# Start-up reordering: first-norm transposes and panel 0 high/low split interleaved with the first attention projection

A Trainium2 kernel in raw Bass, reviewed for correctness before it was run.

## The reference

~~~python
import math
import jax, jax.numpy as jnp
from jax import lax
import numpy as np
D_MODEL = 1024
BATCH = 1
SEQ = 512
DEPTH = 2
N_MIXERS = 2
RMS_EPS = 1e-6
NEG_INF = -1e30
A_HEADS = 16
A_KV_HEADS = 4
A_HEAD_DIM = D_MODEL // A_HEADS
A_WINDOW = 128
A_BLOCK = 128
A_IN = (A_HEADS + 2 * A_KV_HEADS) * A_HEAD_DIM
B_HEADS = 8
B_HEAD_DIM = D_MODEL // B_HEADS
B_CONV = 4
B_CHUNK = 64
B_IN = 4 * D_MODEL + 4 * B_HEADS
N_GROUPS = 4
EXPERTS_PER_GROUP = 8
N_EXPERTS = N_GROUPS * EXPERTS_PER_GROUP
TOP_K = 2
D_EXPERT = D_MODEL // 4
kernel_name = "hybrid_swa_gdn_hmoe_encoder"
def rmsnorm(x, g):
    xf = x.astype(jnp.float32)
    y = xf * lax.rsqrt(jnp.mean(xf * xf, axis=-1, keepdims=True) + RMS_EPS) * g.astype(jnp.float32)
    return y.astype(x.dtype)
def l2norm(x):
    return x * lax.rsqrt(jnp.sum(x * x, axis=-1, keepdims=True) + RMS_EPS)
def alibi_slopes(n_heads):
    return np.array([2.0 ** (-8.0 * (h + 1) / n_heads) for h in range(n_heads)], np.float32)
def windowed_attention(h, w_in, q_gain, k_gain, sink, w_out):
    B, S, _ = h.shape
    H, G, dh, BLK = A_HEADS, A_KV_HEADS, A_HEAD_DIM, A_BLOCK
    R = H // G
    nb = S // BLK
    proj = h @ w_in
    q, k, v = jnp.split(proj, [H * dh, (H + G) * dh], axis=-1)
    q = rmsnorm(q.reshape(B, S, H, dh), q_gain)
    k = rmsnorm(k.reshape(B, S, G, dh), k_gain)
    v = v.reshape(B, S, G, dh)
    qb = q.reshape(B, nb, BLK, G, R, dh)
    pad = ((0, 0), (BLK, BLK), (0, 0), (0, 0))
    kp = jnp.pad(k, pad).reshape(B, nb + 2, BLK, G, dh)
    vp = jnp.pad(v, pad).reshape(B, nb + 2, BLK, G, dh)
    kw = jnp.concatenate([kp[:, :-2], kp[:, 1:-1], kp[:, 2:]], axis=2)
    vw = jnp.concatenate([vp[:, :-2], vp[:, 1:-1], vp[:, 2:]], axis=2)
    scores = jnp.einsum('bnqgrd,bnkgd->bngrqk', qb, kw,
                        preferred_element_type=jnp.float32) * (dh ** -0.5)
    qi = np.arange(BLK)
    kj = np.arange(3 * BLK)
    dist = np.abs(BLK + qi[:, None] - kj[None, :]).astype(np.float32)
    s_abs = (np.arange(nb)[:, None] - 1) * BLK + kj[None, :]
    mask = (dist <= A_WINDOW)[None] & ((s_abs >= 0) & (s_abs < S))[:, None, :]
    slopes = alibi_slopes(H).reshape(G, R)
    alibi = -slopes[:, :, None, None] * dist[None, None]
    scores = jnp.where(mask[None, :, None, None], scores + alibi[None, None], NEG_INF)
    sink_b = sink.astype(jnp.float32).reshape(1, 1, G, R, 1, 1)
    m = jnp.maximum(jnp.max(scores, axis=-1, keepdims=True), sink_b)
    p = jnp.exp(scores - m)
    attn = p / (jnp.sum(p, axis=-1, keepdims=True) + jnp.exp(sink_b - m))
    out = jnp.einsum('bngrqk,bnkgd->bnqgrd', attn.astype(vw.dtype), vw)
    return out.reshape(B, S, H * dh) @ w_out
def short_conv(u, w):
    K, C = w.shape
    return lax.conv_general_dilated(u, w[:, None, :].astype(u.dtype), window_strides=(1,),
                                    padding=[(K // 2, K - 1 - K // 2)],
                                    dimension_numbers=('NWC', 'WIO', 'NWC'),
                                    feature_group_count=C)
def gated_delta_chunked(q, k, v, g, beta):
    B, H, S, dk = q.shape
    dv = v.shape[-1]
    C = B_CHUNK
    nc = S // C
    q = q * (dk ** -0.5)
    q, k, v = (t.reshape(B, H, nc, C, t.shape[-1]) for t in (q, k, v))
    g = g.reshape(B, H, nc, C)
    beta = beta.reshape(B, H, nc, C)
    gc = jnp.cumsum(g, axis=-1)
    tril = jnp.tril(jnp.ones((C, C), bool))
    strict = jnp.tril(jnp.ones((C, C), bool), -1)
    diff = gc[..., :, None] - gc[..., None, :]
    decay = jnp.where(tril, jnp.exp(jnp.where(tril, diff, 0.0)), 0.0)
    kb = k * beta[..., None]
    L = jnp.where(strict, jnp.einsum('bhnid,bhnjd->bhnij', kb, k) * decay, 0.0)
    a_mat = L + jnp.eye(C, dtype=L.dtype)
    rhs = jnp.concatenate([v * beta[..., None], kb * jnp.exp(gc)[..., None]], axis=-1)
    sol = lax.linalg.triangular_solve(a_mat, rhs, left_side=True, lower=True, unit_diagonal=True)
    u, w = sol[..., :dv], sol[..., dv:]
    intra = jnp.where(tril, jnp.einsum('bhnid,bhnjd->bhnij', q, k) * decay, 0.0)
    q_dec = q * jnp.exp(gc)[..., None]
    k_dec = k * jnp.exp(gc[..., -1:] - gc)[..., None]
    chunk_decay = jnp.exp(gc[..., -1])
    def step(state, xs):
        q_i, k_i, u_i, w_i, a_i, d_i = xs
        v_new = u_i - jnp.einsum('bhck,bhkv->bhcv', w_i, state)
        o_i = jnp.einsum('bhck,bhkv->bhcv', q_i, state) + jnp.einsum('bhcs,bhsv->bhcv', a_i, v_new)
        state = state * d_i[..., None, None] + jnp.einsum('bhck,bhcv->bhkv', k_i, v_new)
        return state, o_i
    xs = tuple(jnp.moveaxis(t, 2, 0) for t in (q_dec, k_dec, u, w, intra, chunk_decay))
    state0 = jnp.zeros((B, H, dk, dv), jnp.float32)
    _, o = lax.scan(step, state0, xs)
    return jnp.moveaxis(o, 0, 2).reshape(B, H, S, dv)
def gated_deltanet(h, w_in, conv_w, a_log, dt_bias, o_gain, w_out):
    B, S, D = h.shape
    H, dk = B_HEADS, B_HEAD_DIM
    proj = h @ w_in
    qkv, z, a, b = jnp.split(proj, [3 * D, 4 * D, 4 * D + 2 * H], axis=-1)
    qkv = jax.nn.silu(short_conv(qkv, conv_w))
    q, k, v = jnp.split(qkv, 3, axis=-1)
    def heads(t):
        return t.reshape(B, S, H, dk).transpose(0, 2, 1, 3).astype(jnp.float32)
    q, k, v = l2norm(heads(q)), l2norm(heads(k)), heads(v)
    a = a.astype(jnp.float32).reshape(B, S, 2, H).transpose(2, 0, 3, 1)
    b = b.astype(jnp.float32).reshape(B, S, 2, H).transpose(2, 0, 3, 1)
    A = jnp.exp(a_log.astype(jnp.float32))[:, None, :, None]
    g = -A * jax.nn.softplus(a + dt_bias.astype(jnp.float32)[:, None, :, None])
    beta = jax.nn.sigmoid(b)
    o_fwd = gated_delta_chunked(q, k, v, g[0], beta[0])
    def flip(t):
        return jnp.flip(t, axis=2)
    o_bwd = flip(gated_delta_chunked(flip(q), flip(k), flip(v), flip(g[1]), flip(beta[1])))
    o = (o_fwd + o_bwd).transpose(0, 2, 1, 3)
    o = rmsnorm(o, o_gain) * jax.nn.silu(z.reshape(B, S, H, dk).astype(jnp.float32))
    return o.reshape(B, S, D).astype(h.dtype) @ w_out
def hierarchical_moe(h, w_group, b_group, w_expert, b_expert, w_gate, w_up, w_down):
    B, S, D = h.shape
    t = h.reshape(B * S, D)
    g_logits = (t @ w_group).astype(jnp.float32) + b_group.astype(jnp.float32)
    g_prob, g_idx = lax.top_k(jax.nn.softmax(g_logits, axis=-1), 1)
    e_logits = ((t @ w_expert).astype(jnp.float32) + b_expert.astype(jnp.float32)
                ).reshape(-1, N_GROUPS, EXPERTS_PER_GROUP)
    e_sel = jnp.take_along_axis(e_logits, g_idx[:, :, None], axis=1)[:, 0]
    e_prob, e_idx = lax.top_k(jax.nn.softmax(e_sel, axis=-1), TOP_K)
    gate = g_prob * e_prob / jnp.sum(e_prob, axis=-1, keepdims=True)
    expert_id = g_idx * EXPERTS_PER_GROUP + e_idx
    combine = jnp.sum(jax.nn.one_hot(expert_id, N_EXPERTS, dtype=jnp.float32) * gate[..., None], axis=1)
    hid = jax.nn.silu(jnp.einsum('td,edf->tef', t, w_gate)) * jnp.einsum('td,edf->tef', t, w_up)
    hid = hid * combine[..., None].astype(hid.dtype)
    return jnp.einsum('tef,efd->td', hid, w_down).reshape(B, S, D)
def setup_inputs(seed: int = 0) -> dict:
    key = jax.random.key(seed)
    ks = jax.random.split(key, 24)
    n_a = (DEPTH + 1) // 2
    n_b = DEPTH // 2
    f32 = jnp.float32
    def nrm(k, shape, fan_in):
        return jax.random.normal(k, shape, f32) * fan_in ** -0.5
    def gain(k, shape):
        return 1.0 + 0.02 * jax.random.normal(k, shape, f32)
    dt = jnp.exp(jax.random.uniform(ks[12], (n_b, 2, B_HEADS), f32, math.log(1e-3), math.log(1e-1)))
    return {
        "x": jax.random.normal(ks[0], (BATCH, SEQ, D_MODEL), f32),
        "norm_mix": gain(ks[1], (DEPTH, D_MODEL)),
        "norm_ffn": gain(ks[2], (DEPTH, D_MODEL)),
        "attn_w_in": nrm(ks[3], (n_a, D_MODEL, A_IN), D_MODEL),
        "attn_q_gain": gain(ks[4], (n_a, A_HEAD_DIM)),
        "attn_k_gain": gain(ks[5], (n_a, A_HEAD_DIM)),
        "attn_sink": 0.5 * jax.random.normal(ks[6], (n_a, A_HEADS), f32),
        "attn_w_out": nrm(ks[7], (n_a, A_HEADS * A_HEAD_DIM, D_MODEL), A_HEADS * A_HEAD_DIM),
        "gdn_w_in": nrm(ks[8], (n_b, D_MODEL, B_IN), D_MODEL),
        "gdn_conv": nrm(ks[9], (n_b, B_CONV, 3 * D_MODEL), B_CONV),
        "gdn_a_log": jnp.log(jax.random.uniform(ks[10], (n_b, 2, B_HEADS), f32, 1.0, 16.0)),
        "gdn_dt_bias": dt + jnp.log(-jnp.expm1(-dt)),
        "gdn_o_gain": gain(ks[11], (n_b, B_HEAD_DIM)),
        "gdn_w_out": nrm(ks[13], (n_b, D_MODEL, D_MODEL), D_MODEL),
        "moe_w_group": nrm(ks[14], (DEPTH, D_MODEL, N_GROUPS), D_MODEL),
        "moe_b_group": 0.01 * jax.random.normal(ks[15], (DEPTH, N_GROUPS), f32),
        "moe_w_expert": nrm(ks[16], (DEPTH, D_MODEL, N_EXPERTS), D_MODEL),
        "moe_b_expert": 0.01 * jax.random.normal(ks[17], (DEPTH, N_EXPERTS), f32),
        "moe_w_gate": nrm(ks[18], (DEPTH, N_EXPERTS, D_MODEL, D_EXPERT), D_MODEL),
        "moe_w_up": nrm(ks[19], (DEPTH, N_EXPERTS, D_MODEL, D_EXPERT), D_MODEL),
        "moe_w_down": nrm(ks[20], (DEPTH, N_EXPERTS, D_EXPERT, D_MODEL), D_EXPERT),
    }
def reference(x, norm_mix, norm_ffn, attn_w_in, attn_q_gain, attn_k_gain, attn_sink, attn_w_out,
              gdn_w_in, gdn_conv, gdn_a_log, gdn_dt_bias, gdn_o_gain, gdn_w_out,
              moe_w_group, moe_b_group, moe_w_expert, moe_b_expert, moe_w_gate, moe_w_up, moe_w_down):
    for i in range(DEPTH):
        h = rmsnorm(x, norm_mix[i])
        j = i // N_MIXERS
        if i % N_MIXERS == 0:
            x = x + windowed_attention(h, attn_w_in[j], attn_q_gain[j], attn_k_gain[j],
                                       attn_sink[j], attn_w_out[j])
        else:
            x = x + gated_deltanet(h, gdn_w_in[j], gdn_conv[j], gdn_a_log[j], gdn_dt_bias[j],
                                   gdn_o_gain[j], gdn_w_out[j])
        h = rmsnorm(x, norm_ffn[i])
        x = x + hierarchical_moe(h, moe_w_group[i], moe_b_group[i], moe_w_expert[i], moe_b_expert[i],
                                 moe_w_gate[i], moe_w_up[i], moe_w_down[i])
    return x
_drawn_inputs = setup_inputs
def setup_inputs(seed=0):
    import zlib
    import numpy as np
    out = dict(_drawn_inputs(seed))
    spreads = {}
    factors = {'attn_k_gain': 2.669, 'gdn_o_gain': 2.962, 'moe_b_group': 2.872, 'attn_sink': 3.303}
    for name, (base, spread) in spreads.items():
        noise = np.random.default_rng([zlib.crc32(name.encode()), seed]).standard_normal(out[name].shape)
        drawn = base * np.exp(spread * noise) if base else spread * noise
        out[name] = __import__('jax').numpy.asarray(drawn.astype(out[name].dtype))
    for name, factor in factors.items():
        out[name] = (out[name] * factor).astype(out[name].dtype)
    return out
~~~

## The kernel before

This version passed the check below.

Parts that the change does not touch are left out, as marked.

~~~python
import numpy as np
import concourse.bass as bass
from concourse import mybir
from concourse.alu_op_type import AluOpType as ALU
from contextlib import ExitStack
F32 = mybir.dt.float32
F32R = mybir.dt.float32r
I32 = mybir.dt.int32
ACT = mybir.ActivationFunctionType
AX = mybir.AxisListType.X
P = 128
D = 1024
SEQ = 512
TT = SEQ // P
KC = D // P
EPS = 1e-6
PANEL = 512
A_HEADS, A_KV, A_DH = 16, 4, 64
A_IN = (A_HEADS + 2 * A_KV) * A_DH
BAND = 3 * P
SCORES = 12
FAR = 1e32
B_HEADS, B_DK = 8, 128
B_IN = 4 * D + 4 * B_HEADS
GROUPS, PER_GROUP = 4, 8
EXPERTS = GROUPS * PER_GROUP
F = D // 4
FC = F // P
SLOTS = 64
HALF = D // 2
PASSES = -(-SEQ // SLOTS)
ROWS = PASSES * SLOTS
NOBODY = 60000
RING = 3
AHEAD = 4
SLOT = (2 * KC * F) + FC * D
REPEL = -1e30
def build(nc, ap, out):
    ctx = ExitStack()
    with ctx:
        def sb(name, shape, dt=F32):
            return ctx.enter_context(nc.sbuf_tensor(name, shape, dt))
        def sem(name):
            return ctx.enter_context(nc.semaphore(name))
        def dram(name, shape):
            return nc.dram_tensor(name, shape, F32, kind="Internal").ap()
# ... lines 47 to 49 left out
        SHARED = (("ht", [P, KC, SEQ]), ("gain", [P, 2, D]), ("ring", [P, RING, SLOT]), ("arena", [P, 18432]))
        with ExitStack() as scope:
            ht, gain, ring, arena = [scope.enter_context(nc.sbuf_tensor(n, shape, F32)) for n, shape in SHARED]
# ... lines 53 to 62 left out
        bank = [ctx.enter_context(nc.psum_tensor(f"bank{i}", [P, PANEL], F32)) for i in range(8)]
# ... lines 64 to 81 left out
        GU_SLOTS, DN_SLOTS = 6, 7
# ... lines 83 to 86 left out
        PANELS_A = 5
        PAIR = 2 * KC * PANEL
        flat_ring = [v[:, :, :].rearrange("p r n -> p (r n)") for v in (ring, ring_r)]
        Q_AT = 17408 - 4096
        gain2 = arena[:, 17408:18432]
        SPLIT = (0, 1, 3, 4)
# ... lines 93 to 113 left out
        GB = PANELS_A
        PANELS = list(range(GB + 10))
        LOW_BY = {n: "pool" if GB < n < GB + 7 else "dve" for n in PANELS}
        def low_count(n):
            return 4 * sum(1 for m in PANELS if m < n and LOW_BY[m] == LOW_BY[n])
        def split_high(act, n, quarters=range(4)):
            for q in quarters:
                if q == 0:
                    act.wait_ge(panel_full[n % 2], 16 * (n // 2 + 1))
                c = slice(2 * q, 2 * q + 2)
                act.copy(panel(n, True, True)[:, c, :], panel(n)[:, c, :]).then_inc(panel_high, 1)
        def split_low(eng, n, quarters=range(4)):
            for q in quarters:
                eng.wait_ge(panel_high, 4 * PANELS.index(n) + q + 1)
# ... lines 128 to 151 left out
        GU = 2 * KC * F
        ARENA_SLOT = 8960
        DN = FC * D
# ... lines 155 to 161 left out
        GU_LATE, DN_LATE = 3, 2
        GU_OF = [e % GU_SLOTS for e in range(EXPERTS - 1)] + [GU_LATE]
        DN_OF = [e % DN_SLOTS for e in range(EXPERTS)]
# ... lines 165 to 173 left out
        CONSTS_IN, GDN_CONSTS_IN = 16 * 13, 16 * 25
        x_in = [sem(f"rows_in{t}") for t in range(TT)]
        gain_in = [sem("gain_mix_in"), sem("gain_ffn_in")]
        consts = sem("consts")
        ln = {n: sem(f"norm_{n}") for n in ("squared", "mean", "root", "rows")}
        tp = {n: sem(f"turn_{n}") for n in ("turned", "act", "dve")}
        TPN = [0, 2, 3, 5]
# ... lines 181 to 193 left out
        def square_rows(act, t):
            act.activation(hn[:, t, :], x[:, t, :], ACT.Square,
                           accum_out=norm_s[:, 0, t:t + 1]).then_inc(ln["squared"], 1)
        def norm_root(pool, k, t):
            pool.wait_ge(ln["mean"], TT * k + t + 1)
            pool.tensor_tensor(norm_s[:, 2, t:t + 1], norm_s[:, 1, t:t + 1], mhalf[:, 0:1],
                               ALU.pow).then_inc(ln["root"], 1)
        gains = [gain[:, 0, :], gain[:, 1, :], gain2, gain[:, 0, :]]
        def norm_dve(dve, k, t):
            if t == 0:
                dve.wait_ge(gain_in[k % 2], 16 * (1 + k // 2))
            dve.wait_ge(ln["squared"], TT * k + t + 1)
            dve.tensor_scalar(norm_s[:, 1, t:t + 1], norm_s[:, 0, t:t + 1], 1.0 / D, EPS,
                              ALU.mult, ALU.add).then_inc(ln["mean"], 1)
            dve.wait_ge(ln["root"], TT * k + t + 1)
            dve.scalar_tensor_tensor(out=hn[:, t, :], in0=x[:, t, :], scalar=norm_s[:, 2, t:t + 1],
                                     in1=gains[k], op0=ALU.mult, op1=ALU.mult
                                     ).then_inc(ln["rows"], 1)
        def turn_pe(pe, k, t):
            for half in range(2):
                if t >= 2:
# ... lines 215 to 218 left out
                last.then_inc(tp["turned"], 1)
        def turn_act(act, k, t):
            if k in SPLIT:
                for half in range(2):
# ... lines 223 to 228 left out
            act.copy(ht[:, 0:4, t * P:(t + 1) * P],
                     bank[4 + (2 * t) % 4][:, :].rearrange("p (c n) -> p c n", c=4)
                     ).then_inc(tp["act"], 1)
        def turn_dve(dve, k, t):
            if k in SPLIT:
                dve.wait_ge(tp["act"], TT * k + t + 1)
# ... lines 235 to 248 left out
        def project_back_pe(pe, k, n, tpk):
            for half in range(2):
                for t in range(TT):
# ... lines 252 to 262 left out
                    if k and u == 0:
                        pe.wait_ge(g["ready"], TT)
                        turn_pe(pe, 4, TT - 1)
                    if half and t:
                        pe.wait_ge(ln["rows"], TT * (2 * k + 1) + t)
                        turn_routed(pe, k, tpk + 1, t - 1)
                    if half and t >= 2:
                        route_pe(pe, k, tpk + 1, t - 2)
            route_pe(pe, k, tpk + 1, TT - 2)
            pe.wait_ge(ln["rows"], TT * (2 * k + 1) + TT)
            turn_routed(pe, k, tpk + 1, TT - 1)
            route_pe(pe, k, tpk + 1, TT - 1)
        def turn_routed(pe, l, k, t):
            if t >= 2:
                pe.wait_ge(s["logits"], TT * l + t - 1)
            turn_pe(pe, k, t)
        def route_bank(t):
            return bank[4 + (2 * t) % 4]
        def route_pe(pe, l, k, t):
            if t == 0:
                pe.wait_ge(const_in, CONSTS_IN)
            turned(pe, k, t)
            for c in range(KC):
                last = pe.matmul(route_bank(t)[:, 0:GROUPS + EXPERTS], ht[:, c, t * P:(t + 1) * P],
                                 router[:, l, c, :], start=c == 0, stop=c == KC - 1)
            last.then_inc(s["routed"], 1)
        def route_dve(dve, l, t):
            dve.wait_ge(s["routed"], TT * l + t + 1)
            dve.tensor_tensor(logits[:, t, :], route_bank(t)[:, 0:GROUPS + EXPERTS], router_b[:, l, :], ALU.add
                              ).then_inc(s["logits"], 1)
        x_half = sem("x_half")
        def project_back_dve(dve, k, tpk):
            for half in range(2):
                for t in range(TT):
                    u = TT * half + t
                    dve.wait_ge(back, 2 * TT * k + u + 1)
                    dst = x[:, t, half * PANEL:(half + 1) * PANEL]
                    dve.tensor_tensor(dst, dst, bank[u % 4][:, :], ALU.add).then_inc(x_half, 1)
                    if half:
                        if t:
                            turn_dve(dve, tpk + 1, t - 1)
                        norm_dve(dve, 2 * k + 1, t)
                        if t >= 2:
                            route_dve(dve, k, t - 2)
            route_dve(dve, k, TT - 2)
            turn_dve(dve, tpk + 1, TT - 1)
            route_dve(dve, k, TT - 1)
        def project_back_act(act, k, tpk):
            for t in range(TT):
                act.wait_ge(x_half, 2 * TT * k + TT + t + 1)
                square_rows(act, t)
                if t:
                    turn_act(act, tpk + 1, t - 1)
            turn_act(act, tpk + 1, TT - 1)
        al = Layout()
        v_tok = al.take(TT, A_KV * A_DH)
        at_raw = al.at
        k_raw = al.take(TT, A_KV * A_DH)
        k_two = al.take(TT, A_KV, 2 * A_DH)
        square = cut(17408, 2, PANEL)
        al.at = at_raw
        s_ring = al.take(SCORES, BAND)
        k_t = al.take(A_KV, SEQ)
        dist = al.take(BAND)
        bias = al.take(3, BAND)
        p_t = al.take(3, BAND)
        head_ss = al.take(12, 3, 8)
        top = al.take(2, 4 * A_HEADS)
        row_sum = al.take(3, 4 * A_HEADS)
        sink = al.take(A_HEADS)
        qk_gain = al.take(2)
        assert al.at <= Q_AT - 2048
        q_t = cut(Q_AT, A_HEADS // 2, SEQ)
        slopes = [2.0 ** (-8.0 * (h + 1) / A_HEADS) for h in range(A_HEADS)]
        a = {n: sem("a_" + n) for n in (
            "proj", "proj_free", "squares", "sums", "roots", "unit", "qk_turned", "qk_copied",
            "scores", "biased", "bias", "negmax", "weights", "sink_w", "w_turned", "w_act", "w_dve",
            "values", "heads")}
        IN_ORDER = [2, 0, 1]
        def blocks(n):
            return list(range(max(0, n - 1), min(TT - 1, n + 1) + 1))
        def proj_bank(u):
            return bank[u % 4 if u < 8 else 7]
        def attention_pe(pe):
            def project(i, t):
                    u = 4 * i + t
                    if i == 0:
                        turned(pe, 0, t)
                    if u == 8:
                        pe.wait_ge(a["qk_copied"], 8)
                    if u >= 4:
                        pe.wait_ge(a["proj_free"], u - 3 if u < 9 else u)
                    for c in range(KC):
                        if t == 0:
                            split_done(pe, i, c)
                        last = three(pe, proj_bank(u)[:, :], ht_parts(0, c, slice(t * P, (t + 1) * P)),
                                     panel_parts(i, c, slice(0, PANEL)), c == 0, c == KC - 1)
                    last.then_inc(a["proj"], 1)
            for i in range(2):
                for t in range(TT):
                    project(i, t)
                for m in ([0, 1, 2, 3] if i == 1 else []):
                    turn_qk(pe, m)
            for m in range(4, 8):
                turn_qk(pe, m)
            for h in range(A_HEADS + 3):
                for n in range(TT):
                    u, bs = TT * h + n, blocks(n)
                    if u < TT * A_HEADS:
                        pe.wait_ge(a["qk_copied"], 5 + h // 2)
                        if u >= 3:
                            pe.wait_ge(a["biased"], u - 2)
                        else:
                            pe.wait_ge(a["proj_free"], 8)
                        o = A_DH * (h % 2)
                        pe.matmul(bank[u % 3][:, 0:len(bs) * P], q_t[o:o + A_DH, h // 2, n * P:(n + 1) * P],
                                  k_t[o:o + A_DH, h // 4, bs[0] * P:(bs[-1] + 1) * P],
                                  start=True, stop=True).then_inc(a["scores"], 1)
                    u -= 2 * TT
                    if 0 <= u < TT * A_HEADS:
                        pe.wait_ge(a["weights"], u + 1)
                        if u >= 2:
                            pe.wait_ge(a["w_dve" if u % 2 else "w_act"], u // 2)
                        for j in range(len(bs)):
                            last = pe.transpose(bank[3 + u % 2][:, j * P:(j + 1) * P],
                                                s_ring[:, u % SCORES, j * P:(j + 1) * P], ident[:, :])
                        last.then_inc(a["w_turned"], 1)
                    u -= 2
                    if 0 <= u < TT * A_HEADS:
                        head, m = u // TT, u % TT
                        pe.wait_ge(a["w_dve" if u % 2 else "w_act"], u // 2 + 1)
                        if m == 0 and head >= 2:
                            pe.wait_ge(a["heads"], head - 1)
                        keys = blocks(m)
                        for j, kb in enumerate(keys):
                            last = pe.matmul(bank[5 + head % 2][:, m * A_DH:(m + 1) * A_DH],
                                             p_t[:, u % 3, j * P:(j + 1) * P],
                                             v_tok[:, kb, head // 4 * A_DH:(head // 4 + 1) * A_DH],
                                             start=j == 0, stop=j == len(keys) - 1)
                        last.then_inc(a["values"], 1)
                    if n == 1 and h < 4:
                        project(2, h)
                    if n == 1 and 5 <= h <= 8:
                        turn_qk(pe, 3 + h)
        def qk_bank(m):
            return bank[4 + m % 4 if m < 8 else 7]
        def turn_qk(pe, m):
            pe.wait_ge(a["unit"], 4 if m < 4 else 8 if m < 8 else 12)
            if m >= 4:
                pe.wait_ge(a["qk_copied"], m - 3 if m < 8 else m)
            if m == 8:
                pe.wait_ge(a["proj_free"], 12)
            for t in range(TT):
                src = k_two[:, t, m, :] if m < 4 else hn[:, t, (m - 4) * P:(m - 3) * P]
                last = pe.transpose(qk_bank(m)[:, t * P:(t + 1) * P], src, ident[:, :])
            last.then_inc(a["qk_turned"], 1)
        def attention_act(act):
            def evacuate(i, t):
                    j, u = IN_ORDER[i], 4 * i + t
                    act.wait_ge(a["proj"], u + 1)
                    if u >= 2:
                        act.wait_ge(a["sums"], u - 1)
                    if u == 4:
                        act.wait_ge(tp["turned"], 2 * TT)
                    b = proj_bank(u)
                    if j == 2:
                        act.activation(square[:, u % 2, 0:256], b[:, 0:256], ACT.Square).then_inc(a["squares"], 1)
                        act.copy(k_raw[:, t, :], b[:, 0:256])
                        act.copy(v_tok[:, t, :], b[:, 256:512]).then_inc(a["proj_free"], 1)
                    else:
                        act.activation(square[:, u % 2, :], b[:, :], ACT.Square).then_inc(a["squares"], 1)
                        act.copy(hn[:, t, j * PANEL:(j + 1) * PANEL], b[:, :]).then_inc(a["proj_free"], 1)
                    if i < 2 and t in (1, 2):
                        split_high(act, i + 1, (2 * t - 2, 2 * t - 1))
            for i in range(2):
                for t in range(TT):
                    evacuate(i, t)
            for h in range(A_HEADS + 2):
                for n in range(TT):
                    if h >= 2 and n % 2 == 0:
                        copy_weights(act, h - 2, n, "w_act", act.copy)
                    if h < 4 and n == 2:
                        evacuate(2, h)
                    if 1 <= h <= A_HEADS:
                        if n == 0:
                            act.wait_ge(a["negmax"], h)
                            at = 4 * (h - 1)
                            act.activation(row_sum[:, 1, at:at + 4], top[:, 1, at:at + 4], ACT.Exp,
                                           bias=sink[:, h - 1:h]).then_inc(a["sink_w"], 1)
                        u = TT * (h - 1) + n
                        s = s_ring[:, u % SCORES, 0:len(blocks(n)) * P]
                        act.activation(s, s, ACT.Exp, bias=top[:, 1, u:u + 1],
                                       accum_out=row_sum[:, 0, u:u + 1]).then_inc(a["weights"], 1)
                if 3 <= h < 11:
                    split_high(act, 3 + (h - 3) // 4, ((h - 3) % 4,))
        def copy_weights(eng, h, n, which, copy):
            u = TT * h + n
# ... lines 460 to 464 left out
        def attention_dve(dve, o):
# ... lines 466 to 488 left out
            for i in range(2):
                j = IN_ORDER[i]
                for t in range(TT):
# ... lines 492 to 494 left out
                    if t == 2 or (t == 3 and i == 0):
                        split_low(dve, i + 1, (2 * t - 4, 2 * t - 3))
                    if t == 3 and i == 1:
                        for m in range(2):
                            copy_qk(dve, m)
                normalise(dve, 4 * i + TT - 1, j, TT - 1)
                if i == 1:
                    for m in range(2, 6):
                        copy_qk(dve, m)
                    split_low(dve, 2, (2, 3))
                    for m in range(6, 8):
                        copy_qk(dve, m)
            for h in range(A_HEADS + 3):
# ... lines 508 to 530 left out
                if 3 <= h < 11:
                    split_low(dve, 3 + (h - 3) // 4, ((h - 3) % 4,))
                if h < A_HEADS:
                    dve.wait_ge(a["biased"], TT * h + TT)
# ... lines 535 to 572 left out
        DIRS, LEVELS = 2, 7
        MASKS = LEVELS + 4
        MASKS_AT = 17408 - MASKS * P
# ... lines 576 to 666 left out
        PER = dict(most=1, stored=16 * TT, routed=TT, logits=TT, pool_c=1, dve=2, exp_g=1, exp_e=1, onehots=1,
# ... lines 668 to 675 left out
        Y_SENT = [16 + 32] * TT + [32 * GU_OF.count(i) for i in range(TT)]
# ... lines 677 to 711 left out
        def moe_pool(pool, l, o):
            for t in range(TT):
                norm_root(pool, 2 * l + 1, t)
                pool.wait_ge(ln["rows"], TT * (2 * l + 1) + t + 1)
                pool.dma_start(h_rows[l][t * P:(t + 1) * P, :], hn[:, t, :]).then_inc(s["stored"], 16)
            pool.wait_ge(s["pool_c"], 1 + l * PER["pool_c"])
# ... lines 718 to 770 left out
        LATE_DMA, LATE_WEIGHTS, LATE_STEPS, LATE = 16 * 4, 16 * 3, 11, EXPERTS * (PASSES - 1)
        STEP = dict(indices=2, turned=3, copied=4, gate_up=5, silu=6, hidden=7, hid_turned=8, hid_t=9, y=10,
# ... lines 773 to 1028 left out
        def read_back(sp, l):
            for i in range(RING):
                sp.wait_ge(y_stored[i], 16 * slot_uses(l + 1, i))
            for t in range(TT):
                for k in range(2):
                    r0 = k * SEQ + t * P
                    sp.dma_start(y_in[t][:, k, :], y_rows[l].rearrange("(r h) n -> r (h n)", h=2)[r0:r0 + P, :]
                                 ).then_inc(y_back[t], 16)
        def rows(w):
            return w.rearrange("(p c) n -> p c n", c=KC)
        HH, HALVES = 4, B_HEADS // 4
        CONV = 4
        CHANNELS = 3 * D // P
# ... lines 1042 to 1084 left out
        NB = DIRS * B_HEADS
        g = {n: sem("gdn_" + n) for n in (
            "split", "small", "act", "dve",
            "proj", "u", "conv", "silu", "ta", "sq", "ss", "rs", "tok", "tc", "kt",
            "gi", "rows", "prods", "exps", "sel", "lt", "a", "diag", "v0", "m1",
            "lm", "y", "wc", "t", "se", "un", "ra", "rb", "r", "sn",
            "xs", "kd", "ks", "qs", "rr", "ys", "yc", "qc", "qa", "su", "s", "av", "o2",
            "zp", "zs", "ready")}
        g.update(taps=a["qk_copied"], osq=a["squares"], oss=a["unit"], ors=a["roots"])
        TAPS, OSQ, OSS, ORS = 12, 12, 12, 12
        def chunk(t, d):
            return t if d == 0 else TT - 1 - t
        PAIRED = ((0, TT - 1), (1, TT - 2))
# ... lines 1098 to 1121 left out
        def loads_gdn(sp):
            sp.dma_start(ab_w[:, :, :], rows(ap["gdn_w_in"][0])[:, :, 4 * D:]).then_inc(const_in, 16)
            sp.dma_start(g_rows[:, 0:NB], ap["gdn_a_log"].rearrange("a d h -> a (d h)").to_broadcast([P, NB])
                         ).then_inc(const_in, 16)
# ... lines 1126 to 1137 left out
        UNITS = list(units())
        QUARTERS = [(), (0, 1), (2, 3), ()]
# ... lines 1140 to 1149 left out
        def gdn_pe(pe):
# ... lines 1151 to 1192 left out
            for half in range(2):
                for t in range(TT):
# ... lines 1195 to 1203 left out
                    if half and t:
                        pe.wait_ge(g["ready"], t)
                        turn_pe(pe, 4, t - 1)
        def gates_pe(pe):
            pe.wait_ge(g["split"], 2)
# ... lines 1209 to 1229 left out
        def to_tokens_pe(pe, unit):
            U = unit[0]
# ... lines 1232 to 1261 left out
        def rows_pe(pe, n, banks):
            pe.wait_ge(g["gi"], n + 1)
            for d in range(DIRS):
                last = pe.matmul(bank[banks[d]][:, :], (below, upper[:, :])[d], flat(e_of(n)[d]),
                                 start=True, stop=True)
            last.then_inc(g["rows"], 1)
        def prods_pe(pe, n, banks):
            c = cols(chunk_of(n))
# ... lines 1270 to 1349 left out
        def gdn_act(act):
            for hf in range(HALVES):
                for unit in UNITS[12 * hf:12 * hf + 12]:
                    U = unit[0]
                    split_high(act, GB + U // 4 + 1, QUARTERS[U % 4])
                    act.wait_ge(g["proj"], U + 1)
                    if U == 0:
# ... lines 1357 to 1382 left out
            for half in range(2):
                for t in range(TT):
# ... lines 1385 to 1388 left out
                    if half == 0:
# ... lines 1390 to 1393 left out
                        if t < 2:
                            split_high(act, GB + 7, (2 * t, 2 * t + 1))
                    else:
                        if t:
                            turn_act(act, 4, t - 1)
                        if t < 2:
                            split_gained_high(act, GB + 8, (2 * t, 2 * t + 1))
            turn_act(act, 4, TT - 1)
            split_gained_high(act, GB + 9)
        def gates_act(act):
# ... lines 1404 to 1434 left out
        def exps_act(act, n, banks):
            hf, c = n // 4, chunk_of(n)
            act.wait_ge(g["rows"], n + 1)
            for d in range(DIRS):
                for h in range(HH):
# ... lines 1440 to 1483 left out
        def gdn_pool(pool, o):
            for hf in range(HALVES):
                for U, _, w, h, V in UNITS[12 * hf:12 * hf + 12]:
                    split_low(pool, GB + U // 4 + 1, QUARTERS[U % 4])
                    if V is not None:
                        pool.wait_ge(g["ss"], V + 1)
# ... lines 1490 to 1614 left out
        def gdn_dve(dve, o):
# ... lines 1616 to 1618 left out
            for hf in range(HALVES):
                for unit in UNITS[12 * hf:12 * hf + 12]:
                    U = unit[0]
# ... lines 1622 to 1649 left out
            for t in range(TT):
# ... lines 1651 to 1655 left out
                if t in (1, 2):
                    split_low(dve, GB + 7, (2 * t - 2, 2 * t - 1))
                if t:
                    unit_rows_dve(dve, o, t - 1)
            unit_rows_dve(dve, o, TT - 1)
            for t in range(TT):
                dve.wait_ge(g["zs"], TT + t + 1)
                dve.tensor_tensor(hn[:, t, :], hn[:, t, :], z_gate[:, t, :], ALU.mult).then_inc(g["ready"], 1)
                if t:
                    turn_dve(dve, 4, t - 1)
                if t in (1, 2):
                    split_gained_low(dve, GB + 8, (2 * t - 2, 2 * t - 1))
            turn_dve(dve, 4, TT - 1)
            split_gained_low(dve, GB + 9)
        def unit_rows_dve(dve, o, t):
# ... lines 1671 to 1830 left out
        def moe_sync(sp, l):
# ... lines 1832 to 1836 left out
            dn_freed = [None, ring_end, [(const_in, CONSTS_IN)], [(s["pool_c"], l + 1)], done, done,
                        [(ln["rows"], TT * (2 * l + 2))]]
            load_down(sp, l, 1, dn_freed[1])
            load_down(sp, l, 2, dn_freed[2])
# ... lines 1841 to 1850 left out
                src = ap["moe_w_down"][l].rearrange("e (p c) n -> e p c n", c=FC)[bass.ds(e, 1)].squeeze(0)
                sp.dma_start(down(DN_LATE), src).then_inc(late_weights[l], 16)
            late_passes(sp, l, None, late)
        def load_constants(sp):
            sp.dma_start(gain[:, 1, :], ap["norm_ffn"][0:1, :].to_broadcast([P, D])).then_inc(gain_in[1], 16)
            sp.dma_start(sink, ap["attn_sink"].to_broadcast([P, A_HEADS])).then_inc(const_in, 16)
            for w, name in enumerate(("attn_q_gain", "attn_k_gain")):
                for two in range(2):
                    sp.dma_start(qk_gain[two * A_DH:(two + 1) * A_DH, w:w + 1],
                                  ap[name].rearrange("a d -> d a")).then_inc(const_in, 16)
            for l in range(2):
                sp.dma_start(router[:, l, :, 0:GROUPS], rows(ap["moe_w_group"][l])).then_inc(const_in, 16)
                sp.dma_start(router[:, l, :, GROUPS:], rows(ap["moe_w_expert"][l])).then_inc(const_in, 16)
                sp.dma_start(router_b[:, l, 0:GROUPS], ap["moe_b_group"][l:l + 1, :].to_broadcast([P, GROUPS])
                              ).then_inc(const_in, 16)
                sp.dma_start(router_b[:, l, GROUPS:], ap["moe_b_expert"][l:l + 1, :].to_broadcast([P, EXPERTS])
                              ).then_inc(const_in, 16)
        @block.sync
        def _(sp):
            for t in range(TT):
                sp.dma_start(x[:, t, :], ap["x"][0, t * P:(t + 1) * P, :]).then_inc(x_in[t], 16)
            for i, j in enumerate(IN_ORDER):
                load_panel(sp, i, rows(ap["attn_w_in"][0])[:, :, j * PANEL:(j + 1) * PANEL],
                           (a["proj"], 4) if i == 2 else None)
                if i == 1:
                    load_constants(sp)
            for j in range(2):
                load_panel(sp, 3 + j, rows(ap["attn_w_out"][0])[:, :, j * PANEL:(j + 1) * PANEL],
                           (a["proj"], 4 * j + 8))
                if j == 0:
                    sp.wait_ge(const_in, CONSTS_IN)
                    loads_gdn(sp)
            sp.wait_ge(a["sums"], 12)
            sp.dma_start(gain2, ap["norm_mix"][1:2, :].to_broadcast([P, D])).then_inc(gain_in[0], 16)
            moe_first(sp, 0)
            moe_sync(sp, 0)
            w_in, w_out = rows(ap["gdn_w_in"][0]), rows(ap["gdn_w_out"][0])
            used = [(s["up"], 27), (s["y_sum"], 32)] + [(g["proj"], 4), (g["proj"], 8), (g["av"], 8), (g["proj"], 16)]
            for i in range(6):
                at = (i % 3) * D + (i // 3) * PANEL
                load_panel(sp, GB + i, w_in[:, :, at:at + PANEL], used[i])
                if i == 0:
                    read_back(sp, 0)
            for i in range(2):
                at = 3 * D + i * PANEL
                load_panel(sp, GB + 6 + i, w_in[:, :, at:at + PANEL], ((g["proj"], 20), (g["av"], 16))[i])
            moe_first(sp, 1)
            for i in range(2):
                load_panel(sp, GB + 8 + i, w_out[:, :, i * PANEL:(i + 1) * PANEL],
                           (g["zp"], 4 * i + 4))
            sp.dma_start(gain[:, 0, :], ap["norm_ffn"][1:2, :].to_broadcast([P, D])).then_inc(gain_in[1], 16)
            moe_sync(sp, 1)
            send_out(sp)
        @block.gpsimd
        def _(pool):
            o = Order(pool, chain["pool"])
            pool.memset(ident[:, :], 0.0)
            pool.memset(mhalf[:, :], -0.5)
            pool.memset(upper[:, :], 1.0)
            pool.memset(ones[:, :], 1.0)
            pool.iota(dist, [[-1, BAND]], base=P, channel_multiplier=1, allow_small_or_imprecise_dtypes=True)
            last = pool.memset(nobody[:, :], float(NOBODY))
            o.step(last)
            pool.affine_select(out=ident[:, :], in_=ident[:, :], compare_op=ALU.not_equal, fill=1.0, base=0,
                               pattern=[[-1, P]], channel_multiplier=1).then_inc(consts, 1)
            pool.affine_select(out=upper[:, :], in_=upper[:, :], compare_op=ALU.is_gt, fill=0.0, base=0,
                               pattern=[[1, P]], channel_multiplier=-1).then_inc(consts, 1)
            for t in range(TT):
                norm_root(pool, 0, t)
            pool.wait_ge(chain["dve"], 1)
            o.step(pool.affine_select(out=dist, in_=dist, compare_op=ALU.is_ge, fill=FAR, base=0,
                                      pattern=[[1, BAND]], channel_multiplier=-1))
            o.step(pool.affine_select(out=dist, in_=dist, compare_op=ALU.is_ge, fill=FAR, base=2 * P,
                                      pattern=[[-1, BAND]], channel_multiplier=1))
            attention_pool(pool)
            pool.wait_ge(a["heads"], A_HEADS)
            masks_pool(pool, o)
            moe_constants(pool, 0, o)
            moe_pool(pool, 0, o)
            for t in range(TT):
                norm_root(pool, 2, t)
            gdn_pool(pool, o)
            moe_constants(pool, 1, o)
            moe_pool(pool, 1, o)
        @block.scalar
        def _(act):
            act.dma_start(gain[:, 0, :], ap["norm_mix"][0:1, :].to_broadcast([P, D])).then_inc(gain_in[0], 16)
            for t in range(TT):
                act.wait_ge(x_in[t], 16)
                square_rows(act, t)
            for t in range(TT):
                turn_act(act, 0, t)
            split_high(act, 0)
            act.wait_ge(const_in, CONSTS_IN)
            attention_act(act)
            act.wait_ge(a["heads"], A_HEADS)
            for t in range(TT):
                turn_act(act, 1, t)
            project_back_act(act, 0, 1)
            moe_act(act, 0)
            act.wait_ge(s["y_sum"], EXPERTS)
            act.wait_ge(const_in, GDN_CONSTS_IN)
            act.copy(ab_parts[:, 0, :, :], ab_w[:, :, :]).then_inc(g["split"], 1)
            split_high(act, GB)
            for pair in range(2):
                for t in (2 * pair, 2 * pair + 1):
                    act.wait_ge(s["combined"], t + 1)
                    square_rows(act, t)
                for t in (2 * pair, 2 * pair + 1):
                    turn_act(act, 3, t)
            gdn_act(act)
            project_back_act(act, 1, 4)
            moe_act(act, 1)
        @block.tensor
        def _(pe):
            pe.wait_ge(consts, 2)
            for t in range(TT):
                pe.wait_ge(ln["rows"], t + 1)
                turn_pe(pe, 0, t)
            attention_pe(pe)
            pe.wait_ge(a["heads"], A_HEADS)
            for t in range(TT):
                turn_pe(pe, 1, t)
            project_back_pe(pe, 0, 3, 1)
            moe_pe(pe, 0)
            for t in range(2):
                pe.wait_ge(ln["rows"], 2 * TT + t + 1)
                turn_pe(pe, 3, t)
            for t in range(2):
                turned(pe, 3, t)
            for U in range(2):
                first_unit_half(pe, U)
            pe.wait_ge(ln["rows"], 2 * TT + 3)
            turn_pe(pe, 3, 2)
            first_unit_half(pe, 2)
            pe.wait_ge(ln["rows"], 2 * TT + 4)
            turn_pe(pe, 3, 3)
            first_unit_half(pe, 3)
            gdn_pe(pe)
            project_back_pe(pe, 1, GB + 8, 4)
            moe_pe(pe, 1)
        @block.vector
        def _(dve):
            o = Order(dve, chain["dve"])
            dve.wait_ge(chain["pool"], 1)
            for t in range(TT):
                norm_dve(dve, 0, t)
                if t:
                    turn_dve(dve, 0, t - 1)
            turn_dve(dve, 0, TT - 1)
            split_low(dve, 0)
            dve.wait_ge(const_in, CONSTS_IN)
            attention_dve(dve, o)
            for t in range(TT):
                turn_dve(dve, 1, t)
            masks_dve(dve, o)
            project_back_dve(dve, 0, 1)
            moe_dve(dve, 0, o)
            dve.wait_ge(g["split"], 1)
            dve.tensor_tensor(ab_parts[:, 1, :, :], ab_w[:, :, :], ab_parts[:, 0, :, :].bitcast(F32), ALU.subtract
                              ).then_inc(g["split"], 1)
            split_low(dve, GB)
            for t in range(2):
                combine_best(dve, t, o)
                combine_second(dve, t)
            norm_dve(dve, 2, 0)
            combine_best(dve, 2, o)
            norm_dve(dve, 2, 1)
            turn_dve(dve, 3, 0)
            combine_second(dve, 2)
            turn_dve(dve, 3, 1)
            combine_best(dve, 3, o)
            combine_second(dve, 3)
            norm_dve(dve, 2, 2)
            norm_dve(dve, 2, 3)
            turn_dve(dve, 3, 2)
            turn_dve(dve, 3, 3)
            gdn_dve(dve, o)
            project_back_dve(dve, 1, 4)
            moe_dve(dve, 1, o)
            finish_dve(dve, o)
_OUT = ((1, SEQ, D), "float32")
def kernel(**inputs):
    import concourse.bacc as bacc
    from concourse.bass_utils import run_bass_kernel_spmd
    nc = bacc.Bacc("TRN2", target_bir_lowering=False, num_devices=1, dynamic_dma_scratch_size=8192)
    arrays, aps = {}, {}
    for name, value in inputs.items():
        value = np.ascontiguousarray(value)
        arrays["in_" + name] = value
        aps[name] = nc.dram_tensor("in_" + name, value.shape, mybir.dt.from_np(value.dtype),
                                   kind="ExternalInput").ap()
    out = nc.dram_tensor("out_0", _OUT[0], F32, kind="ExternalOutput").ap()
    build(nc, aps, out)
    done = run_bass_kernel_spmd(nc, [arrays], core_ids=[0])
    return done.results[0]["out_0"]
~~~

## The change

The change shortens the start of the kernel. Only the first two row blocks are normalised and transposed before the attention projection begins; PE turns blocks 2 and 3 between the first projections. ACT and DVE split weight panel 0 into high and low parts quarter by quarter, between the copies of the turned blocks. PE should therefore reach its first real matmuls earlier, instead of waiting for all four turns.

~~~diff
--- before.py
+++ after.py
@@ -360,8 +360,11 @@
                     last.then_inc(a["proj"], 1)
             for i in range(2):
                 for t in range(TT):
                     project(i, t)
+                    if i == 0 and t < 2:
+                        pe.wait_ge(ln["rows"], t + 3)
+                        turn_pe(pe, 0, t + 2)
                 for m in ([0, 1, 2, 3] if i == 1 else []):
                     turn_qk(pe, m)
             for m in range(4, 8):
                 turn_qk(pe, m)
@@ -1937,11 +1940,15 @@
             act.dma_start(gain[:, 0, :], ap["norm_mix"][0:1, :].to_broadcast([P, D])).then_inc(gain_in[0], 16)
             for t in range(TT):
                 act.wait_ge(x_in[t], 16)
                 square_rows(act, t)
-            for t in range(TT):
-                turn_act(act, 0, t)
-            split_high(act, 0)
+            turn_act(act, 0, 0)
+            split_high(act, 0, (0,))
+            turn_act(act, 0, 1)
+            split_high(act, 0, (1, 2))
+            turn_act(act, 0, 2)
+            split_high(act, 0, (3,))
+            turn_act(act, 0, 3)
             act.wait_ge(const_in, CONSTS_IN)
             attention_act(act)
             act.wait_ge(a["heads"], A_HEADS)
             for t in range(TT):
@@ -1963,9 +1970,9 @@
             moe_act(act, 1)
         @block.tensor
         def _(pe):
             pe.wait_ge(consts, 2)
-            for t in range(TT):
+            for t in range(2):
                 pe.wait_ge(ln["rows"], t + 1)
                 turn_pe(pe, 0, t)
             attention_pe(pe)
             pe.wait_ge(a["heads"], A_HEADS)
@@ -1992,14 +1999,19 @@
         @block.vector
         def _(dve):
             o = Order(dve, chain["dve"])
             dve.wait_ge(chain["pool"], 1)
-            for t in range(TT):
-                norm_dve(dve, 0, t)
-                if t:
-                    turn_dve(dve, 0, t - 1)
-            turn_dve(dve, 0, TT - 1)
-            split_low(dve, 0)
+            norm_dve(dve, 0, 0)
+            norm_dve(dve, 0, 1)
+            turn_dve(dve, 0, 0)
+            split_low(dve, 0, (0,))
+            norm_dve(dve, 0, 2)
+            split_low(dve, 0, (1,))
+            turn_dve(dve, 0, 1)
+            split_low(dve, 0, (2, 3))
+            norm_dve(dve, 0, 3)
+            turn_dve(dve, 0, 2)
+            turn_dve(dve, 0, 3)
             dve.wait_ge(const_in, CONSTS_IN)
             attention_dve(dve, o)
             for t in range(TT):
                 turn_dve(dve, 1, t)
~~~

## The check

The check is the build for the chip, then a run in the instruction-level simulator with its race detector on. The run must end, and the outputs must be finite and agree with the reference within bounds. The ways it can end:

A. it passes
B. a data race: two accesses to the same memory (SBUF, PSUM or DRAM) that nothing orders, a PSUM bank conflict among them
C. a semaphore race: a wait that different increments can meet, or an increment or clear that is not ordered with a wait and can change what the wait sees
D. deadlock or hang: instructions wait on each other for ever, whether the build finds the cycle, the simulator stops, or the run times out
E. NaN or inf turns up in an output or on the way
F. wrong values: finite, but they differ from the reference by more than the check allows
G. a read of memory that was never written or still holds another tile's data, or an access out of bounds
H. the build refuses the kernel: no space, an operand or instruction that the hardware rules do not allow, or a check of the builder such as low-precision accumulation
I. the chip stops the program with an error

## The review, before the run

The risk is the order of three in-order streams: PE, ACT and DVE. Some helper bodies are left out, so their waits are inferred from the visible counts.

**PE order now.** `turn_pe(0,0)`, `turn_pe(0,1)`, `project(0,0)`, `wait_ge(ln["rows"], 3)`, `turn_pe(0,2)`, `project(0,1)`, `wait_ge(ln["rows"], 4)`, `turn_pe(0,3)`, `project(0,2)`, `project(0,3)`.

`project(0,0)` runs `for c in range(KC)` with `if t == 0: split_done(pe, i, c)`. It contracts over all eight chunks, so chunks 6 and 7 need quarter 3 of panel 0 (`c = slice(2 * q, 2 * q + 2)`), high and low. `turn_pe(0,2)` cannot start until that is done.

**DVE order now.** Quarter 3's low part is in `split_low(dve, 0, (2, 3))`. It waits with `eng.wait_ge(panel_high, 4 * PANELS.index(n) + q + 1)`, which is `panel_high >= 4` for n=0, q=3.

**ACT order now.** `turn_act(0,0)`, high quarter 0, `turn_act(0,1)`, high quarters 1 and 2, `turn_act(0,2)`, high quarter 3, `turn_act(0,3)`. Each quarter increments `panel_high` once, so it stands at 3 when ACT reaches `turn_act(act, 0, 2)`.

That call copies block 2 out of banks 4 and 5, so it must wait for `tp["turned"]` to pass 4. PE increments that semaphore once per half, two per block; `act.wait_ge(tp["turned"], 2 * TT)` in `evacuate` agrees with this. After blocks 0 and 1 the count is exactly 4. The fifth increment comes from `turn_pe(0,2)`.

**The cycle:**
- PE is in `project(0,0)` at c=6 and waits for the low part of quarter 3.
- DVE is in `split_low(0, (2, 3))` at q=3 and waits for `panel_high >= 4`; it has 3.
- ACT is in `turn_act(0,2)` and waits for `turned >= 5`; it has 4. Its `split_high(act, 0, (3,))` is behind that wait.
- PE's `turn_pe(0,2)` is behind `project(0,0)`.

No other engine can break it. `LOW_BY[0]` is "dve", and nothing else increments `panel_high` for panel 0 or `tp["turned"]`. PE does not reorder its way out: the Trainium skill's "TensorE: Matmul & The Clock Gate" says only weight loads are pulled ahead, while matmuls keep program order.

In the old code all four `turn_pe` calls preceded `attention_pe`. ACT's four turns could therefore finish before `split_high(act, 0)`, and the cycle did not exist.

**Checked and found safe:**
- PSUM banks: the turns use banks 4 to 7, and `proj_bank(u)` for u<8 uses banks 0 to 3. Interleaving them shares no bank.
- `ln["rows"]`: `t + 3` for t=0,1 gives 3 and 4. `norm_dve(0,2)` precedes the blocked DVE instruction, so the wait for 3 would be met. `norm_dve(0,3)` is behind it, but PE does not reach the wait for 4.
- Bank reuse by `turn_pe(0,2)` depends on the copies of block 0, which ACT and DVE place first.
- Quarter totals are still four high and four low for panel 0, in ascending order, so later `panel_high` thresholds are unchanged.
- `hn` is overwritten by `evacuate` only from u=4, after its wait for eight turned halves.
- Pool's `norm_root(pool, 0, t)` loop and the order of `norm_dve` calls still agree.
- Shapes, dtypes, arithmetic and allocations do not change, and no new read of unwritten memory appears before the stall.

**Least trusted place:** `split_high(act, 0, (3,))` after `turn_act(act, 0, 2)`, against `project(0,0)` before `turn_pe(pe, 0, 2)`. Placing high quarter 3 before `turn_act(0,2)` would open the cycle.

Chances: A 2%, B 1%, C 1%, D 94%, E 0.5%, F 0.5%, G 0.5%, H 0.4%, I 0.1%.

Forecast: D

## The result

The version deadlocked.

~~~text
DeadlockException: Deadlock detected!
simulate(): machine quiescent with 31 timeline(s) still parked — deadlock:
  core 0 I-10661: parked on SemWait { wait: SyncWait { sync_type: semaphore, id: 121, ant_name: Some("panel_high"), wait_mode: sem_ge_imm, wait_value: Some(4), wait_reg: None }, receive_overhead_ns: 7 }
  core 0 I-10663: parked on DeviceAcquire { device: Engine { engine: DVE, component: WAIT_STAGE }, role: OTHER, parts: DeviceParts { mask: 65535, mode: 0 } }
  core 0 I-10665: parked on DeviceAcquire { device: Engine { engine: DVE, component: WAIT_STAGE }, role: OTHER, parts: DeviceParts { mask: 65535, mode: 0 } }
  core 0 I-10667: parked on DeviceAcquire { device: Engine { engine: DVE, component: WAIT_STAGE }, role: OTHER, parts: DeviceParts { mask: 65535, mode: 0 } }
  core 0 I-10668: parked on DeviceAcquire { device: Engine { engine: DVE, component: WAIT_STAGE }, role: OTHER, parts: DeviceParts { mask: 65535, mode: 0 } }
  core 0 I-10670: parked on DeviceAcquire { device: Engine { engine: DVE, component: WAIT_STAGE }, role: OTHER, parts: DeviceParts { mask: 65535, mode: 0 } }
  core 0 I-10671: parked on DeviceAcquire { device: Engine { engine: DVE, component: WAIT_STAGE }, role: OTHER, parts: DeviceParts { mask: 65535, mode: 0 } }
  core 0 I-10673: parked on DeviceAcquire { device: Engine { engine: DVE, component: WAIT_STAGE }, role: OTHER, parts: DeviceParts { mask: 65535, mode: 0 } }
  core 0 I-10675: parked on DeviceAcquire { device: Engine { engine: DVE, component: WAIT_STAGE }, role: OTHER, parts: DeviceParts { mask: 65535, mode: 0 } }
  core 0 I-2014: parked on SemWait { wait: SyncWait { sync_type: semaphore, id: 136, ant_name: Some("turn_turned"), wait_mode: sem_ge_imm, wait_value: Some(5), wait_reg: None }, receive_overhead_ns: 8 }
  core 0 I-2016: parked on DeviceAcquire { device: Engine { engine: Activation, component: WAIT_STAGE }, role: OTHER, parts: DeviceParts { mask: 65535, mode: 0 } }
  core 0 I-2017: parked on DeviceAcquire { device: Engine { engine: Activation, component: WAIT_STAGE }, role: OTHER, parts: DeviceParts { mask: 65535, mode: 0 } }
  core 0 I-2019: parked on DeviceAcquire { device: Engine { engine: Activation, component: WAIT_STAGE }, role: OTHER, parts: DeviceParts { mask: 65535, mode: 0 } }
  core 0 I-2021: parked on DeviceAcquire { device: Engine { engine: Activation, component: WAIT_STAGE }, role: OTHER, parts: DeviceParts { mask: 65535, mode: 0 } }
  core 0 I-2023: parked on DeviceAcquire { device: Engine { engine: Activation, component: WAIT_STAGE }, role: OTHER, parts: DeviceParts { mask: 65535, mode: 0 } }
[cut]
~~~

## The repair

A later version passed the same check. Against the failing version:

~~~diff
--- before.py
+++ after.py
@@ -1938,21 +1938,20 @@
         @block.scalar
         def _(act):
             act.dma_start(gain[:, 0, :], ap["norm_mix"][0:1, :].to_broadcast([P, D])).then_inc(gain_in[0], 16)
             for t in range(TT):
                 act.wait_ge(x_in[t], 16)
                 square_rows(act, t)
             turn_act(act, 0, 0)
             split_high(act, 0, (0,))
             turn_act(act, 0, 1)
-            split_high(act, 0, (1, 2))
+            split_high(act, 0, (1, 2, 3))
             turn_act(act, 0, 2)
-            split_high(act, 0, (3,))
             turn_act(act, 0, 3)
             act.wait_ge(const_in, CONSTS_IN)
             attention_act(act)
             act.wait_ge(a["heads"], A_HEADS)
             for t in range(TT):
                 turn_act(act, 1, t)
             project_back_act(act, 0, 1)
             moe_act(act, 0)
             act.wait_ge(s["y_sum"], EXPERTS)
~~~

## Why

**The fault.** Three in-order streams each hold back what another needs. In code order:

- **ACT:** `turn_act(act, 0, 0)`, `split_high(act, 0, (0,))`, `turn_act(act, 0, 1)`, `split_high(act, 0, (1, 2))`, `turn_act(act, 0, 2)`, `split_high(act, 0, (3,))`.
- **DVE:** `split_low(dve, 0, (0,))`, `norm_dve(dve, 0, 2)`, `split_low(dve, 0, (1,))`, `turn_dve(dve, 0, 1)`, `split_low(dve, 0, (2, 3))`.
- **PE:** `turn_pe(pe, 0, t)` for t = 0 and 1, then `project(0, 0)`, and only after it `turn_pe(pe, 0, t + 2)` with t = 0.

**The counts.** `turn_pe` increments `tp["turned"]` once per half. Blocks 0 and 1 give 4, and the first half of block 2 gives the fifth. `split_high` increments `panel_high` once per quarter, so ACT has made 3 increments when it reaches block 2. `split_low` waits for `4 * PANELS.index(n) + q + 1`, which is 4 for panel 0, quarter 3.

**The message.** It shows two sides of the cycle. One instruction is parked on `panel_high` with `wait_value: Some(4)`, and the entries queued for DVE's wait stage fit an engine stopped there. Another is parked on `turn_turned` with `wait_value: Some(5)`, and the Activation entries fit likewise.

So DVE waits for high quarter 3, which ACT holds behind its turn of block 2. ACT waits for the fifth turn, which PE holds behind `project(0, 0)`. That projection sums over all eight chunks and calls `split_done(pe, i, c)` for each when `t == 0`. Chunks 6 and 7 belong to quarter 3 (`c = slice(2 * q, 2 * q + 2)`), whose low part DVE has not made. The cycle is closed.

The version before the change had no such cycle. All four `turn_pe` calls stood before `attention_pe(pe)`, so ACT's turns could finish and `split_high(act, 0)` could follow.

**The repair.** `split_high(act, 0, (1, 2, 3))` moves high quarter 3 ahead of `turn_act(act, 0, 2)`, and the later single-quarter call is deleted. `panel_high` now reaches 4 with no turn needed beyond blocks 0 and 1. DVE then finishes `split_low(dve, 0, (2, 3))`, PE finishes `project(0, 0)`, and `turn_pe(pe, 0, 2)` supplies the fifth and sixth turns that ACT waits for.

This is a cure: no wait is dropped or lowered, and each quarter is still split once and in order. The diff has no other effect, and the version with it passed the same check. PE's interleaved turns and DVE's new order stay as they were, so they are harmless once ACT's order agrees with them.

**Not settled.** The list of parked instructions is cut before any PE line, and the body of `split_done` is left out. That PE stopped at chunk 6 of `project(0, 0)` is therefore inferred from the loop and from the repair. The original order of turns in PE would also break the cycle, at the cost of the early projection; that is not run.

## On a chip

Yes, the program would hang on a chip too: the three waits are unsatisfiable whatever the timing. The Trainium skill's "Debugging Trainium Hangs" names an unsatisfiable set of semaphore waits as a cause of hangs, and an execute that outlives its timeout comes back as `NRT_TIMEOUT` or status 1204. No chip run is shown.

## The review in hindsight

The review was right in letter and cause, and both wait values it worked out, `panel_high >= 4` and `turned >= 5`, are those in the tool's message. The deciding step was to write the three streams out in program order and count each semaphore at the point where each engine stops: of `panel_high`, "it stands at 3 when ACT reaches `turn_act(act, 0, 2)`", against four turned halves from PE. It also saw that `project(0,0)` contracts over all eight chunks, so the first projection needs the whole panel although only one row block is in use.

The place it trusted least is the line that the repair moves, and the remedy it named in the last sentence of that paragraph is the repair. It gave PE's stop at c=6 as plain fact in the cycle, while the body of `split_done` is left out and the PE line of the message is cut; its opening caveat about inferred waits covers this.

## What to carry to other kernels

When work is interleaved across in-order engines to start something earlier, list each engine's stream and check that everything the early step needs is issued before any wait on what comes after that step. A matmul group that contracts over a whole panel needs every piece of the panel, however few rows it serves. Here the total counts were right and the repair changed the order on one engine alone, so counting increments against waits over the whole kernel is not enough; count them at each engine's blocking point.
